# A change to a kernel

A Trainium2 kernel in raw Bass. Each change is traced through the code before it is run; then its result is given, and at the end why.

## The inputs

From the reference program:

~~~python
D_MODEL = 1024
BATCH = 1
SEQ = 1024
DEPTH = 1
DEC_BATCH = 8
DEC_SEQ = 8
PAST_LEN = 1024
PAGE_SIZE = 128
D_MIX = D_MODEL
H_DIFF = 4
QK_HEAD_DIM = D_MIX // 16
V_HEAD_DIM = 2 * QK_HEAD_DIM
DIFF_WIDTH = H_DIFF * V_HEAD_DIM
A_GROUPS = 4
A_WIDTH = D_MIX - DIFF_WIDTH
A_GROUP_DIM = A_WIDTH // A_GROUPS
CHUNK = 128
Q_COLS = H_DIFF * 2 * QK_HEAD_DIM
K_COLS = Q_COLS
V_COLS = DIFF_WIDTH
IN_COLS = Q_COLS + K_COLS + V_COLS + 2 * A_WIDTH
D_FF = 11 * D_MODEL // 4
CONV_W = 3
REL_BUCKETS = 32
REL_MAX_EXACT = REL_BUCKETS // 2
REL_MAX_DIST = 128
Q_BLOCK = 128
NORM_EPS = 1e-6
SUBLN_EPS = 1e-5
NEG_INF = -1e30
kernel_name = "hymba_diffattn_chunkmlp_convffn_step"
_drawn_inputs = setup_inputs
def setup_inputs(seed: int = 0) -> dict:
    key = jax.random.key(seed)
    ks = jax.random.split(key, 32)
    f = jnp.float32
    n_pages = PAST_LEN // PAGE_SIZE
    n_pool = (DEC_BATCH * n_pages * 5) // 4
    def nrm(k, shape, scale=1.0):
        return jax.random.normal(k, shape, f) * scale
    def gain(k, shape):
        return 1.0 + 0.05 * jax.random.normal(k, shape, f)
    page_table = jax.random.permutation(ks[5], n_pool)[:DEC_BATCH * n_pages]
    page_table = page_table.reshape(DEC_BATCH, n_pages).astype(jnp.int32)
    return {
        "x_prompt": nrm(ks[0], (BATCH, SEQ, D_MODEL)),
        "x_sample": nrm(ks[1], (DEC_BATCH, DEC_SEQ, D_MODEL)),
        "cache_k": nrm(ks[2], (DEPTH, n_pool, PAGE_SIZE, H_DIFF, 2 * QK_HEAD_DIM)),
        "cache_v": nrm(ks[3], (DEPTH, n_pool, PAGE_SIZE, H_DIFF, V_HEAD_DIM)),
        "state_conv": nrm(ks[4], (DEPTH, DEC_BATCH, CONV_W - 1, 2 * D_FF)),
        "page_table": page_table,
        "rel_bias": nrm(ks[6], (REL_BUCKETS, H_DIFF), 0.5),
        "norm_mix_pre": gain(ks[7], (DEPTH, D_MODEL)),
        "norm_mix_post": gain(ks[8], (DEPTH, D_MODEL)),
        "norm_ffn_pre": gain(ks[9], (DEPTH, D_MODEL)),
        "norm_ffn_post": gain(ks[10], (DEPTH, D_MODEL)),
        "w_in": nrm(ks[11], (DEPTH, D_MODEL, IN_COLS), D_MODEL ** -0.5),
        "lambda_q1": nrm(ks[12], (DEPTH, QK_HEAD_DIM), 0.1),
        "lambda_k1": nrm(ks[13], (DEPTH, QK_HEAD_DIM), 0.1),
        "lambda_q2": nrm(ks[14], (DEPTH, QK_HEAD_DIM), 0.1),
        "lambda_k2": nrm(ks[15], (DEPTH, QK_HEAD_DIM), 0.1),
        "subln_gain": gain(ks[16], (DEPTH, V_HEAD_DIM)),
        "sgu_ln_gain": gain(ks[17], (DEPTH, A_WIDTH)),
        "sgu_ln_bias": nrm(ks[18], (DEPTH, A_WIDTH), 0.02),
        "w_spatial": nrm(ks[19], (DEPTH, A_GROUPS, CHUNK, CHUNK), CHUNK ** -0.5),
        "b_spatial": 1.0 + nrm(ks[20], (DEPTH, A_GROUPS, CHUNK), 0.02),
        "w_out": nrm(ks[21], (DEPTH, D_MIX, D_MODEL), D_MIX ** -0.5),
        "w_up": nrm(ks[22], (DEPTH, D_MODEL, 2 * D_FF), D_MODEL ** -0.5),
        "conv_w": nrm(ks[23], (DEPTH, CONV_W, 2 * D_FF), CONV_W ** -0.5),
        "conv_b": nrm(ks[24], (DEPTH, 2 * D_FF), 0.02),
        "w_down": nrm(ks[25], (DEPTH, D_FF, D_MODEL), D_FF ** -0.5),
    }
def setup_inputs(seed=0):
    import zlib
    import numpy as np
    out = dict(_drawn_inputs(seed))
    spreads = {}
    factors = {'lambda_q2': 64.0,
     'sgu_ln_bias': 2.993,
     'b_spatial': 15.268,
     'conv_b': 3.468,
     'lambda_q1': 4.275,
     'subln_gain': 5.384}
    for name, (base, spread) in spreads.items():
        noise = np.random.default_rng([zlib.crc32(name.encode()), seed]).standard_normal(out[name].shape)
        drawn = base * np.exp(spread * noise) if base else spread * noise
        out[name] = __import__('jax').numpy.asarray(drawn.astype(out[name].dtype))
    for name, factor in factors.items():
        out[name] = (out[name] * factor).astype(out[name].dtype)
    return out
~~~

## The kernel

This version passes the check below. Parts that the changes do not touch are left out, as marked.

~~~python
import math
from contextlib import ExitStack
import numpy as np
import concourse.bass as bass
from concourse import mybir
ALU = mybir.AluOpType
ACT = mybir.ActivationFunctionType
AX = mybir.AxisListType
F32 = mybir.dt.float32
F32R = mybir.dt.float32r
I32 = mybir.dt.int32
P = 128
D = 1024
KD = D // P
SEQ = 1024
QB = SEQ // P
NB, DS = 8, 8
NS = NB * DS
NTOK = NS + SEQ
CW = 364
NPAD = 3 * CW
STEPS = SEQ // P + 1
H, DH, DV = 4, 64, 128
# ... lines 24 to 26 left out
AW = 512
# ... lines 28 to 46 left out
def bucket_lines():
    dist = 2 * P - 1 - np.arange(LINE)
    table = np.zeros((BUCKETS + 1, LINE), np.float32)
    for x, d in enumerate(dist):
# ... lines 51 to 63 left out
def build(nc, x_prompt, x_sample, cache_k, cache_v, state_conv, page_table, rel_bias,
# ... lines 65 to 72 left out
def _program(ctx, nc, x_prompt, x_sample, cache_k, cache_v, state_conv, page_table, rel_bias,
# ... lines 74 to 79 left out
    def at(name, offset, shape, dt=F32):
        return nc.alloc_sbuf_tensor_at(name, shape, dt, offset=BASE + offset)
    class Region:
        def __init__(self, start, end):
            self.at, self.end = start, end
        def put(self, name, shape, dt=F32):
            t = at(name, self.at, shape, dt)
            self.at += (int(np.prod(shape[1:])) * 4 + 31) // 32 * 32
            assert self.at <= self.end, (name, self.at, self.end)
            return t
    TOP = 212800
    ACT_BYTES = KD * NPAD * 4
    act_hi = at("act_hi", 0, [P, KD, NPAD], F32R)
    act_lo = at("act_lo", ACT_BYTES, [P, KD, NPAD], F32R)
    keep = Region(2 * ACT_BYTES, 2 * ACT_BYTES + 14000)
    ident = keep.put("ident", [P, P])
    far_min = keep.put("far_min", [P, 4, 2])
    pages = keep.put("pages", [1, NB * NPAGE], I32)
    keep.put("spare", [P, P - 8 - NB * NPAGE])
    gain = keep.put("gain", [P, D])
    sub_gain = keep.put("sub_gain", [P, DV])
    small = keep.put("small", [P, 256])
# ... lines 102 to 121 left out
    stat = keep.put("stat", [P, 128])
# ... lines 123 to 128 left out
    smp_nmax = stat[:, 60:64]
    smp_sum = stat[:, 64:68]
    smp_recip = stat[:, 68:72]
    smp_coef = stat[:, 72:76]
    s_ssq = stat[:, 80:88]
    s_mean = stat[:, 88:96]
    s_rstd = stat[:, 96:104]
    ssq2 = small[:, 180:189]
    rstd2 = small[:, 190:199]
    mean_sq2 = small[:, 200:209]
    ssq3 = small[:, 210:219]
    rstd3 = small[:, 220:229]
    mean_sq3 = small[:, 230:239]
    SCRATCH = keep.at
    scratch = keep.put("scratch", [P, 512])
# ... lines 144 to 151 stand in the diff
    proj = Region(R0, TOP)
    qT = proj.put("qT", [P, H, NTOK])
    kT = proj.put("kT", [P, H, NTOK])
    R1 = proj.at
# ... lines 156 to 161 stand in the diff
    w_hi = proj.put("w_hi", [P, 2, KD, GC], F32R)
    w_lo = proj.put("w_lo", [P, 2, KD, GC], F32R)
    norm = Region(R0, R1)
    x_in = norm.put("x_in", [P, 3, D])
    x_nrm = norm.put("x_nrm", [P, 2, D])
    junk = norm.put("junk", [P, D])
    ws_nat = norm.put("ws_nat", [P, AG, P])
    ws_bd = norm.put("ws_bd", [NS, AG, NS])
    gate = Region(proj.at, TOP)
    wsT = gate.put("wsT", [P, AG, P])
    wbT = gate.put("wbT", [NS, AG, NS])
    bs = gate.put("bs", [P, AG, P])
    bs_smp = gate.put("bs_smp", [P, AG, NB, DS])
    ln_g = gate.put("ln_g", [P, AW])
    ln_b = gate.put("ln_b", [P, AW])
    g_sum = gate.put("g_sum", [P, 2, AG, P])
    k_rows = gate.put("k_rows", [P, 2, AW])
    early = Region(R1, R2)
    rel_sb = early.put("rel_sb", [BUCKETS, H])
    rel_rep = early.put("rel_rep", [P, H, P])
    lines_sb = early.put("lines_sb", [P, LINE])
    line_out = early.put("line_out", [P, H, LINE])
    lam_in = early.put("lam_in", [P, 4, DH])
    lam_prod = early.put("lam_prod", [P, 2, DH])
    toeplitz = nc.dram_tensor("toeplitz", [H, P, LINE], F32)
    res = at("res", 0, [P, KD, NPAD])
    lo_place = Region(ACT_BYTES, 2 * ACT_BYTES)
    kt_a, kt_b, kt_mid = (lo_place.put(n, [P, 2, 4, 2, H, 32]) for n in ("kt_a", "kt_b", "kt_mid"))
    prob0 = lo_place.put("prob0", [P, 2, SEQ])
    s_prob0_late = lo_place.put("s_prob0_late", [P, 512])
    s_prob0 = at("s_prob0", 2 * ACT_BYTES + 1024, [P, 512])
    BIAS = TOP - 3 * H * 2 * P * 4
    bias = Region(BIAS, TOP)
    qp = bias.put("qp", [P, NB, H, 32])
    bias_sb = bias.put("bias_sb", [P, H, 4 * P])
    vpage0 = at("vpage0", R1, [P, NPAGE, 512])
    att = Region(R2, BIAS)
    kt_first = att.put("kt_first", [P, 2, 4, 2, H, 32])
    prob1 = att.put("prob1", [P, SEQ])
    AT_SB = att.at
    at_sb = att.put("at_sb", [P, 2, SEQ])
    o_nrm = att.put("o_nrm", [P, QB, DV])
    V1 = att.at
    vpage1 = att.put("vpage1", [P, NPAGE, 512])
    s_at = att.put("s_at", [P, NPAGE, NS])
    c_mat = att.put("c_mat", [P, 3, NS])
    own = att.put("own", [P, NB // 2, NS])
# ... lines 209 to 215 stand in the diff
    HEAD = NTOK * 4
    wo_place = [R0 + 4 * D * k for k in range(3)] + [R0 + H * HEAD + 4 * D * k for k in range(3)] + [R0 + 12 * D, R0 + H * HEAD + 12 * D]
    wo_raw = [at(f"wo_raw{k}", a, [P, D]) for k, a in enumerate(wo_place)]
    wo_lo = [at(f"wo_lo{k}", a, [P, D], F32R) for k, a in enumerate(wo_place)]
    gain_post = at("gain_post", BIAS + 4 * D, [P, D])
    gain2 = at("gain2", BIAS + 8 * D, [P, D])
    assert 12 * D <= 3 * HEAD and 16 * D <= H * HEAD
    prj = Region(R2 - STEPS * AW * 4, V1)
    wo_hi = prj.put("wo_hi", [P, KD, D], F32R)
    x_res = prj.put("x_res", [P, 2, D])
    prj = Region(R1, R2 - STEPS * AW * 4)
    y_nrm = prj.put("y_nrm", [P, 2, D])
    x_mid = prj.put("x_mid", [P, 2, D])
    s_sq = at("s_sq", S_SQ, [P, 512])
    prj = Region(V1, BIAS + 4 * D)
    x2_nrm = prj.put("x2_nrm", [P, 2, D])
    junk2 = prj.put("junk2", [P, D])
    KEEP_STATES = prj.at
# ... lines 234 to 236 left out
    conv_place = Region(prj.at, TOP)
    ffn = Region(R0, KEEP_STATES)
# ... lines 239 to 246 left out
    WU_AT = R2 - STEPS * AW * 4
# ... lines 248 to 252 left out
    h_sb = [ffn.put("h_gate", [P, NPAD]), at("h_up", SCRATCH, [P, NPAD])]
    g_hi = ffn.put("g_hi", [P, 2, NS + NTOK], F32R)
    g_lo = ffn.put("g_lo", [P, 2, SEQ], F32R)
    RAW_END = conv_place.at
    conv = conv_place.put("conv", [P, 2, NTOK])
    cp_nat = at("cp_nat", RAW_END + 4 * NTOK, [2 * JF, 2, P])
    G_HI, G_LO = 4 * (NS + NTOK), 4 * SEQ
    g2_hi = [at("g2_hi0", RAW_END - G_HI - G_LO, [P, NS + NTOK], F32R), at("g2_hi1", 0, [P, NS + NTOK], F32R)]
    g2_lo = [at("g2_lo0", RAW_END - G_LO, [P, SEQ], F32R), at("g2_lo1", G_HI, [P, SEQ], F32R)]
    wd2_hi = [at(f"wd2_hi{e}", WU_AT + 4 * D * e, [P, D], F32R) for e in range(2)]
    wd2_lo = [at(f"wd2_lo{e}", WU_AT + 4 * D * (2 + e), [P, D], F32R) for e in range(2)]
    PS = ctx.enter_context(nc.psum_tensor("PS", [P, 8, 512], F32))
    def sem(name):
        return ctx.enter_context(nc.semaphore(name))
# ... lines 267 to 271 left out
    slot_loaded = [sem(f"slot_loaded{i}") for i in range(3)]
# ... lines 273 to 285 left out
    job_ready = sem("job_ready")
# ... lines 287 to 301 left out
    gate_mul = sem("gate_mul")
    gated_kept = sem("gated_kept")
    sgu_stored = sem("sgu_stored")
# ... lines 305 to 335 left out
    GROUPS = [("va", 0), ("va", 1), ("u", 0), ("u", 1), ("k", 0), ("k", 1), ("q", 0), ("q", 1), ("v", 0), ("v", 1)]
    W_COL = {"va": AC, "u": UC, "k": KC, "q": QC, "v": VC}
    CHUNKS = [slice(CW * c, CW * (c + 1)) for c in range(3)]
    KEPT = [slice(CW * c, min(CW * (c + 1), NTOK)) for c in range(3)]
# ... lines 340 to 342 left out
    for g, (kind, half) in enumerate(GROUPS):
# ... lines 344 to 369 left out
    first_of = {}
    for n, job in enumerate(jobs):
        first_of.setdefault(job[1], n)
    last_k_took = max(took[n][1] for n, job in enumerate(jobs) if job[0] == "k")
    last_gate = max(n for n, job in enumerate(jobs) if job[0] == "gate")
    n_u_done = max(took[n][1] for n, job in enumerate(jobs) if job[0] == "u")
    NSTEP = H * QB
    OB = 4
    def width(i):
        return i % QB + 1 if i // QB < H - 1 else QB - i % QB
    def turns(i):
        return (width(i) + 3) // 4
    def turns_before(i):
        return sum(turns(j) for j in range(i))
# ... lines 384 to 395 left out
    JOINED = (QB, 2 * QB)
    PARTED = (4, QB + 4, 2 * QB + 4)
    def bank_user(i, b):
        return last_user(i - 1 if i - 1 in JOINED else i, b)
    def late_exponent(i):
        return i % 4 == 3 and i < 2 * QB + 4
    def wides_before(i):
        return sum(wide_step(j) for j in range(i))
    def score_from(i):
        return P if width(i) == 5 or i - 1 in JOINED else 512 if second_bank(i) else 0
    def score_cols(i, m):
        return PS[:, 2 * m:2 * m + 2, :].rearrange("p a b -> p (a b)")[:, score_from(i):score_from(i) + P * width(i)]
    def out_bank(i):
        return {NSTEP - 2: 1, NSTEP - 1: 2}.get(i, 6)
# ... lines 410 to 416 stand in the diff
    at_taken = sem("at_taken")
    sqk_ready = sem("sqk_ready")
    qp_ready = sem("qp_ready")
    pv_zero = sem("pv_zero")
    oscore_ready = sem("oscore_ready")
    own_biased = sem("own_biased")
    omax_ready = sem("omax_ready")
    oprob_ready = sem("oprob_ready")
    orows_ready = sem("orows_ready")
    oscaled_ready = sem("oscaled_ready")
    oturn_ready = sem("oturn_ready")
    wo_loaded = [sem(f"wo_loaded{i}") for i in range(2)]
    sscore_ready = sem("sscore_ready")
    smax_ready = sem("smax_ready")
# ... lines 431 to 489 left out
    cs_kept = sem("cs_kept")
    cs_stored = sem("cs_stored")
    fout_ready = sem("fout_ready")
    y_stored = sem("y_stored")
    OUT_BASE = 16 * len(GROUPS)
    UP_BASE = OUT_BASE
    def unit(u):
        return u // 4, u // 2 % 2, u % 2
    def page_index(u, p):
        pr, c, b2 = unit(u)
        return NPAGE * (2 * pr + b2) + 4 * c + p
    SMP_BANK, AT_BANK, PV_BANK, OWN_BANK = 7, 1, 3, 6
    OWN_AT = 2 * DV
    SMP_STEP = [9, 17, 28]
# ... lines 504 to 517 stand in the diff
            ring.append(("out", (i - 7) // OB))
            ring_taken.append((ot_taken, (i - 7) // OB + 1))
        if i >= 1:
            for t in range(turns_before(i - 1), turns_before(i)):
                ring.append(("turn", t))
                ring_taken.append((at_taken, t + 1))
    TILES = [7, 6, 5, 4, 3, 2, 1, 0, 8]
    WO_SPLIT = [3, 5, 4, 2, 1, 6, 7, 0]
    FIRST_K = [5, 4, 3, 2, 1, 6, 7, 0]
    PIECES = [slice(4, 6), slice(0, 4), slice(6, KD)]
    PIECE_OF = [1, 1, 1, 1, 0, 0, 2, 2]
    def ready_split(t, piece=0):
        return piece + 1 if t == 0 else t + 3
    LAST_TURNS = {("turn", turns_before(NSTEP - 2)): 1, ("turn", turns_before(NSTEP - 1)): 0}
    def ring_bank(kind, n):
        return LAST_TURNS.get((kind, n), 4 + ring.index((kind, n)) % 2)
# ... lines 534 to 544 left out
    x_next, next_gained = at("x_next", ACT_BYTES, [P, D]), at("next_gained", ACT_BYTES + 4 * D, [P, D])
# ... lines 546 to 562 left out
    def load_smp_bias(eng):
        eng.wait_ge(line_stored, 16)
        eng.wait_ge(const_ready, 5)
        for b2 in range(2):
            for h in range(H):
                for m in range(2):
                    r = 32 * h + 16 * b2 + 8 * m
                    base = h * P * LINE + P - 1
                    eng.dma_start(smp_bias[r:r + 8, 0:P], bass.AP(toeplitz, base, [[LINE - 1, 8], [1, P]])).then_inc(sbias_loaded, 16)
                    c = P + DS * (6 + b2)
                    eng.dma_start(smp_bias[r:r + 8, c:c + DS],
                                  bass.AP(toeplitz, base + P, [[LINE - 1, 8], [1, DS]])).then_inc(sbias_loaded, 16)
    def state_rows(states, q, n):
        return states[0].rearrange("b r (j c) -> j (b r) c", c=P)[8 * q:8 * q + n]
    def load_w(sp, p):
        kind, half = GROUPS[p // 2]
# ... lines 579 to 581 left out
    def act_split_w(act, g, halves=(0, 1)):
        for p in [2 * g + a for a in halves]:
            act.wait_ge(w_loaded[p % 2], 16 * (p // 2 + 1))
            if g >= 2:
                act.wait_ge(job_ready, first_of[g - 1])
# ... lines 587 to 594 left out
    def _(sp):
        for s in range(STEPS):
            if s >= 3:
                sp.wait_ge(nrm_ready, s - 2)
            sp.dma_start(x_in[0:rows(s), s % 3, :], x_tiles[s]).then_inc(slot_loaded[s % 3], 16)
# ... lines 600 to 604 left out
            if s == 2:
                sp.dma_start(pages[:], page_table.rearrange("b n -> (b n)").rearrange("(a n) -> a n", a=1)).then_inc(setup_loaded, 16)
                for i, lam in enumerate((lambda_q1, lambda_q2, lambda_k1, lambda_k2)):
                    sp.dma_start(lam_in[:, i, :], lam[0:1, :].to_broadcast([P, DH])).then_inc(setup_loaded, 16)
                sp.dma_start(sub_gain[:], subln_gain[0:1, :].to_broadcast([P, DV])).then_inc(setup_loaded, 16)
            if s == 4:
                for p in range(2, 4):
                    sp.wait_ge(w_lo_ready, p - 1)
                    load_w(sp, p)
            if s == 5:
                sp.dma_start(ws_nat[:], w_spatial[0].rearrange("g t s -> t g s")).then_inc(gate_loaded, 16)
                sp.wait_ge(const_ready, 6)
                for b in range(NB):
                    o = slice(DS * b, DS * (b + 1))
                    sp.dma_start(ws_bd[o, :, o], w_spatial[0, :, 0:DS, 0:DS].rearrange("g t s -> t g s")).then_inc(gate_loaded, 16)
                sp.dma_start(bs[:], b_spatial[0:1].to_broadcast([P, AG, P])).then_inc(gate_loaded, 16)
                sp.dma_start(ln_g[:], sgu_ln_gain[0:1, :].to_broadcast([P, AW])).then_inc(gate_loaded, 16)
                sp.dma_start(ln_b[:], sgu_ln_bias[0:1, :].to_broadcast([P, AW])).then_inc(gate_loaded, 16)
# ... lines 623 to 636 stand in the diff
            load_w(sp, p)
            if p % 2 == 1 and p // 2 - 2 < len(PAIR_SETS):
                for n in PAIR_SETS[p // 2 - 2]:
                    load_pair(n)
        load_smp_bias(sp)
        sp.dma_start(select_sb[:], select[:, :]).then_inc(sel_loaded, 16)
        sp.dma_start(gain_col, subln_gain.rearrange("a d -> d a")).then_inc(sel_loaded, 16)
        sp.wait_ge(gate_mul, STEPS)
        for i in range(2):
            sp.wait_ge(krow_stored[i], 16 * ((STEPS + 1 - i) // 2))
# ... lines 647 to 655 stand in the diff
                dst = kt[u][32 * j:32 * j + 32].rearrange("a n i p h t -> a (n i) (p h t)")
                sp.dma_start(dst, src).then_inc(kt_loaded[kt_place(u)], 16)
        def load_values(b):
            if b >= 2:
# ... lines 660 to 665 stand in the diff
        def load_w_out(ks):
# ... lines 667 to 674 stand in the diff
            if half == 1:
# ... lines 676 to 682 stand in the diff
            load_values(2 * pr)
            load_keys(4 * pr + 4)
            load_values(2 * pr + 1)
            load_keys(4 * pr + 5)
        sp.wait_ge(score_ready, 2 * QB * (H - 1))
        load_w_out(range(3))
        load_keys(2 * NB - 2)
        load_w_out(range(3, 6))
        load_keys(2 * NB - 1)
        load_values(NB - 2)
        sp.wait_ge(score_ready, 2 * NSTEP)
        load_w_out(range(6, KD))
        load_values(NB - 1)
        sp.wait_ge(nmax_ready, 2 * NSTEP)
        sp.dma_start(gain_post[:], norm_mix_post[0:1, :].to_broadcast([P, D])).then_inc(gain_loaded, 16)
# ... lines 698 to 728 left out
        def load_ffn(i, first, last):
            for t in range(2 if first else 0, 4):
                sp.wait_ge(wu_lo_ready, 4 * i + t - 1)
                c0 = (t % 2) * FF + P * (t // 2) + 2 * P * i
                src = w_up[0, :, bass.ds(c0, P)].rearrange("(k p) c -> p k c", p=P)
                sp.dma_start(wu_raw[:, t % 2], src).then_inc(w_loaded[t % 2], 16)
            for e in range(2):
                if not first:
                    sp.wait_ge(wd_lo_ready, 2 * i + e - 1)
                sp.dma_start(wd_raw[:, e, :], w_down[0, bass.ds(2 * P * i + P * e, P), :]).then_inc(wd_loaded[e], 16)
# ... lines 739 to 749 left out
        for j, q in enumerate(STATES_FIRST):
# ... lines 751 to 753 left out
        for j, q in enumerate(STATES_LAST):
# ... lines 755 to 764 left out
    def _(act):
        def take_job(n):
            kind, g, half, f, c = jobs[n]
            act.wait_ge(job_ready, n + 1)
            if kind == "va":
                nc.scalar.activation(va[0:rows(c), c, GC * half:GC * half + GC], PS[0:rows(c), bank_of[n], 0:GC],
                                     ACT.Gelu_apprx_tanh).then_inc(act_took, 1)
            elif kind == "u":
                act.wait_ge(line_stored, 16)
                act.wait_ge(lam_step, 3)
                w = KEPT[c].stop - KEPT[c].start
                nc.scalar.activation(uT[:, 2 * half + f, KEPT[c]], PS[:, bank_of[n], 0:w],
                                     ACT.Gelu_apprx_tanh).then_inc(act_took, 1)
            else:
                if c >= 2:
                    act.wait_ge(krow_stored[c % 2], 16 * (c // 2))
                nc.scalar.copy(k_rows[0:rows(c), c % 2, :], PS[0:rows(c), bank_of[n], :]).then_inc(act_took, 1)
                act.wait_ge(act_took, took[n][1])
                act.dma_start(k_out[c], k_rows[0:rows(c), c % 2, :]).then_inc(krow_stored[c % 2], 16)
# ... lines 784 to 790 stand in the diff
                src = PS[:, (2 * s + h) % 4, :].rearrange("p (k t) -> p k t", k=4)[:, :, 0:rows(s)]
                nc.scalar.copy(act_hi[:, 4 * h:4 * h + 4, cols(s)], src).then_inc(xt_hi_ready, 1)
        act.dma_start(rel_sb[:], rel_bias[:, :]).then_inc(line_loaded, 16)
        act.wait_ge(const_ready, 1)
        act.dma_start(lines_sb[0:BUCKETS + 1, :], lines[:, :]).then_inc(line_loaded, 16)
        act.wait_ge(const_ready, 4)
        nc.scalar.activation(stat[:, 104:105], neg_half, ACT.Square)
        for s in range(STEPS):
            act.wait_ge(slot_loaded[s % 3], 16 * (s // 3 + 1))
            if s >= 1:
                act.wait_ge(ssq_ready, s)
            nc.scalar.activation(junk[0:rows(s), :], x_in[0:rows(s), s % 3, :], ACT.Square,
                                 accum_out=ssq[0:rows(s), s:s + 1]).then_inc(ssq_ready, 1)
            if s >= 2:
                xt_hi(s - 1)
# ... lines 806 to 813 left out
                act_split_w(act, 1)
            if s == 4:
                act.wait_ge(line_taken, H)
                act.dma_start(bass.AP(toeplitz, 0, [[LINE, P], [P * LINE, H], [1, LINE]]), line_out[:]).then_inc(line_stored, 16)
        xt_hi(STEPS - 1)
        act.wait_ge(ws_turned, 1)
        nc.scalar.copy(wsT[:], PS[:, 2, :].rearrange("p (g t) -> p g t", g=AG)).then_inc(ws_taken, 1)
        act.wait_ge(ws_turned, 2)
        nc.scalar.copy(wbT[:], PS[0:NS, 3, 0:AG * NS].rearrange("p (g t) -> p g t", g=AG)).then_inc(ws_taken, 1)
        for n in range(STEPS - 3, STEPS):
            take_job(n)
        split = 1
        for n, (kind, g, half, f, c) in enumerate(jobs):
            if g > split - 1 and g + 1 < len(GROUPS) and g + 1 > split:
                split = g + 1
# ... lines 829 to 838 stand in the diff
        nc.scalar.activation(lam_exp, lam_sum, ACT.Exp).then_inc(lam_exp_ready, 1)
        def exponent(i, m):
            act.wait_ge(nmax_ready, 2 * i + m + 1)
            if m == 0 and i >= 2:
                act.wait_ge(turn_ready, turns_before(i - 1))
            if m == 1 and i >= 1:
                act.wait_ge(mix_ready, i)
            w = P * width(i)
            dst = prob0[:, i % 2, 0:w] if m == 0 else prob1[:, 0:w]
            nc.scalar.activation(dst, score_cols(i, m), ACT.Exp, scale=-1.0, bias=nmax[:, i % 4, m:m + 1],
                                 accum_out=prob_sum[:, i % 4, m:m + 1]).then_inc(prob_ready, 1)
        def take_turned(i):
            for t in range(turns(i)):
                at_turn = turns_before(i) + t
                act.wait_ge(turn_ready, at_turn + 1)
# ... lines 854 to 892 left out
        def split_ahead(t, piece=0):
            if t == 0 and piece == 0:
                act.wait_ge(gated_kept, AG)
                act.wait_ge(sscore_ready, 2 * (2 * NB - 2) + 2)
                act.wait_ge(turn_ready, turns_before(NSTEP - 3))
            if t == 0 and piece == 1:
                act.wait_ge(sscore_ready, 4 * NB)
# ... lines 900 to 915 left out
        def split_w_out(k):
# ... lines 917 to 921 left out
            elif k < 6:
                act.wait_ge(sscore_ready, 2)
# ... lines 924 to 927 left out
        act.wait_ge(job_ready, len(jobs))
        exponent(0, 0)
        exponent(0, 1)
        for i in range(NSTEP):
# ... lines 932 to 955 left out
            if i in SMP_STEP:
                smp_take(SMP_STEP.index(i))
# ... lines 958 to 1089 left out
        for j, q in enumerate(STATES_FIRST):
# ... lines 1091 to 1099 left out
        for t, pos in enumerate(NORM_POS[:STEPS - 1]):
# ... lines 1101 to 1111 left out
        for p, (bank, cs) in enumerate(LAST_PIECES):
# ... lines 1113 to 1115 left out
        for j, q in enumerate(STATES_LAST):
# ... lines 1117 to 1121 left out
        for p, (bank, cs) in enumerate(LAST_PIECES):
# ... lines 1123 to 1126 left out
    def _(pool):
# ... lines 1128 to 1137 left out
        def root(src, dst, i, n, scale, eps, done_sem):
            nc.gpsimd.tensor_scalar(mean_sq[0:n, i:i + 1], src, scale, eps, ALU.mult, ALU.add).then_inc(pool_step, 1)
            own_step(pool, pool_step)
            nc.gpsimd.tensor_tensor(dst, mean_sq[0:n, i:i + 1], neg_half[0:n], ALU.pow).then_inc(done_sem, 1)
# ... lines 1142 to 1148 left out
        for i, w in enumerate((wsT, wbT)):
# ... lines 1150 to 1162 left out
        pool.dma_start(sgu_v_sample[0].rearrange("b t c -> (b t) c"), va[0:NS, STEPS - 1, :]).then_inc(sgu_stored, 16)
        pool.wait_ge(sgu_stored, 16)
        pool.wait_ge(gate_mul, STEPS)
# ... lines 1166 to 1169 left out
        pool.wait_ge(job_ready, len(jobs))
# ... lines 1171 to 1180 left out
        pool.wait_ge(sscore_ready, 4 * NB)
        pool.wait_ge(turn_ready, turns_before(NSTEP))
        nc.gpsimd.memset(act_lo[:, :, NTOK:].bitcast(F32), 0.0).then_inc(pad_zero, 1)
        def root2(src, mean, dst, t, src_sem, n, done_sem):
# ... lines 1185 to 1188 left out
            nc.gpsimd.tensor_tensor(dst[0:r, c], mean[0:r, c], neg_half[0:r], ALU.pow).then_inc(done_sem, 1)
# ... lines 1190 to 1201 left out
        def ffn_pool(i, first, last):
# ... lines 1203 to 1206 left out
            nc.gpsimd.tensor_copy(cwi[:], cw[:, :, :, bass.ds(2 * i, 2)]).then_inc(cwi_ready, 1)
            for half in range(2):
                nc.gpsimd.tensor_copy(hsw[:, half, :, :, 0:2], stT[:, bass.ds(JF * half + 2 * i, 2)]).then_inc(hsp_ready, 1)
# ... lines 1210 to 1212 left out
        def keep_states(i):
            for half in range(2):
                nc.gpsimd.tensor_copy(stT[:, bass.ds(JF * half + 2 * i, 2)], hsw[:, half, :, :, DS:]).then_inc(cs_kept, 1)
                nc.gpsimd.tensor_copy(cpT[:, bass.ds(JF * half + 2 * i, 2)], cpw[:, half]).then_inc(cs_kept, 1)
# ... lines 1217 to 1225 left out
        for t, pos in enumerate(NORM_POS[:STEPS - 1]):
# ... lines 1227 to 1243 left out
    def _(dve):
        def bias_tables():
# ... lines 1246 to 1248 left out
            for h in range(H):
# ... lines 1250 to 1287 left out
                dve_split_w(dve, 0, (1,))
            if s == 1:
                take_line(2)
            if s == 2:
                take_line(3)
                lam_tables()
            if s == 8:
                dve_split_w(dve, 1)
        xt_lo(STEPS - 1)
        split = 1
        def layer_stats(s):
            r = rows(s)
            dve.wait_ge(act_took, STEPS + s + 1)
            nc.vector.bn_stats(ln_stats[0:r, 8 * s:8 * s + 6], va[0:r, s, :]).then_inc(dve_step, 1)
            own_step(dve, dve_step)
# ... lines 1303 to 1313 stand in the diff
            dve.wait_ge(ln_rstd_ready, s + 1)
            nc.vector.tensor_scalar(va[0:r, s, :], va[0:r, s, :], ln_mv[0:r, s, 0:1], ln_rstd[0:r, s:s + 1],
                                    ALU.subtract, ALU.mult).then_inc(vc_ready, 1)
        def far_max(i, m):
            dve.wait_ge(first_ready, 2 * wides_before(i) + m + 1)
            nc.vector.tensor_reduce(far_min[:, i % 4, m:m + 1], score_cols(i, m)[:, 0:edge(i)], AX.X, ALU.min).then_inc(far_ready, 1)
        def near_max(i, m):
            h, w = i // QB, P * width(i)
            dve.wait_ge(score_ready, 2 * (i + 1 if i in JOINED else i) + m + 1)
            if wide_step(i):
                dve.wait_ge(far_ready, 2 * wides_before(i) + m + 1)
            c = edge(i) if wide_step(i) else 0
            near = score_cols(i, m)[:, c:w]
            nc.vector.tensor_tensor_reduce(near, near, bias_sb[:, h, 4 * P - (w - c):4 * P], 1.0,
                                           far_min[:, i % 4, m:m + 1] if wide_step(i) else -NEG, ALU.add, ALU.min,
# ... lines 1329 to 1347 left out
        def place_queries():
            dve.wait_ge(qp_zero, 1)
            dve.wait_ge(sqk_ready, 2)
            for b2 in range(2):
                for m in range(2):
                    d = slice(DH * m, DH * m + DH)
                    dst = qp[d].rearrange("p (r b) h c -> p r b h c", b=2)[:, :, b2, :, 16 * b2 + DS * m:16 * b2 + DS * m + DS]
                    src = sq[d].rearrange("p h (r b q) -> p r b h q", b=2, q=DS)[:, :, b2]
                    nc.vector.tensor_copy(dst, src).then_inc(qp_ready, 1)
# ... lines 1357 to 1366 left out
        def smp_softmax(pr, c):
            dve.wait_ge(sscore_ready, 8 * pr + 4 * c + 4)
# ... lines 1369 to 1421 left out
        def split_w_out(k):
            dve.wait_ge(wo_hi_ready, WO_SPLIT.index(k) + 1)
# ... lines 1424 to 1427 left out
            dve.wait_ge(lam_step, 4)
            nc.vector.tensor_tensor(neg_lam, lam_dif, lam_exp[:, 0:1], ALU.subtract).then_inc(lam_ready, 1)
            place_queries()
            dve.wait_ge(sel_loaded, 32)
            dve.wait_ge(lam_ready, 1)
            nc.vector.scalar_tensor_tensor(row_coef, select_sb[:, 65:66], neg_lam, select_sb[:, 64:65],
                                           ALU.mult, ALU.add).then_inc(rowcoef_step, 1)
            nc.vector.tensor_scalar(gain_col, gain_col, 1.0 - LAM_INIT, None, ALU.mult).then_inc(rowcoef_step, 1)
            dve.wait_ge(bias_loaded, 16)
            dve.wait_ge(bias_zero, 1)
            for i in range(2):
                for m in range(2):
                    near_max(i, m)
        for n, (kind, g, half, f, c) in enumerate(jobs):
# ... lines 1442 to 1457 stand in the diff
            if kind in ("q", "k"):
                w = KEPT[c].stop - KEPT[c].start
                dst = (qT if kind == "q" else kT)[:, 2 * half + f, KEPT[c]]
                if kind == "q":
                    nc.vector.tensor_scalar(dst, PS[:, bank_of[n], 0:w], -DH ** -0.5, None, ALU.mult).then_inc(dve_took, 1)
                else:
                    nc.vector.tensor_copy(dst, PS[:, bank_of[n], 0:w]).then_inc(dve_took, 1)
            elif kind == "gate":
                s, w = c, rows(c)
                b_of = bs[:] if s < STEPS - 1 else bs_smp[:].rearrange("p g b t -> p g (b t)")
                if s == 0:
                    dve.wait_ge(act_took, n_u_done)
                    dve.wait_ge(gate_loaded, 16 * (4 + NB))
                    dve.wait_ge(bs_ready, NB)
                if s >= 2:
                    dve.wait_ge(gate_mul, s - 1)
                ps = PS[:, bank_of[n], :].rearrange("p (g t) -> p g t", g=AG)[:, :, 0:w]
                nc.vector.tensor_tensor(g_sum[:, s % 2, :, 0:w], ps, b_of, ALU.add).then_inc(dve_took, 1)
                dve.wait_ge(dve_took, took[n][1])
                nc.vector.tensor_tensor(uT[:, :, cols(s)], g_sum[:, s % 2, :, 0:w], uT[:, :, cols(s)],
                                        ALU.mult).then_inc(gate_mul, 1)
            else:
                r = rows(c)
                vh = slice(GC * half, GC * half + GC)
                if c == 0 and half == 0:
                    dve.wait_ge(job_ready, last_gate + 1)
                    dve.wait_ge(sgu_stored, 16)
                nc.vector.tensor_copy(v_all[0:r, c, vh], PS[0:r, bank_of[n], 0:GC]).then_inc(dve_took, 1)
# ... lines 1486 to 1492 stand in the diff
                if wide_step(i):
                    far_max(i, 0)
                    far_max(i, 1)
                else:
                    near_max(i, 0)
            if i == 3:
                out_norm(i - 3)
            if i >= 1:
                mix(i - 1)
            if i == 1:
                own_max()
            if i in ZERO_STEP and i >= 28:
                zero_values()
            if i == NSTEP - 3:
# ... lines 1507 to 1526 left out
            if i - 1 in SMP_STEP:
                take_rows(SMP_STEP.index(i - 1))
# ... lines 1529 to 1548 left out
        def x2_lo(t):
            for h in range(2):
                dve.wait_ge(xt_hi_ready, 2 * STEPS + 2 * t + h + 1)
                src = PS[:, turn_bank(t, h), :].rearrange("p (k t) -> p k t", k=4)[:, :, 0:rows(t)]
                dst = cols(TILES[t])
                nc.vector.tensor_tensor(act_lo[:, 4 * h:4 * h + 4, dst], src, act_hi[:, 4 * h:4 * h + 4, dst].bitcast(F32),
# ... lines 1555 to 1559 left out
        for t in range(STEPS):
# ... lines 1561 to 1593 left out
            if t == 2:
                for g in range(2):
                    dve.wait_ge(oturn_ready, g + 1)
                    src = PS[:, 1 + g, :].rearrange("p (b h c) -> p h b c", b=4, h=H)[:, :, :, 0:DS]
                    dst = res[:, 0:H, 4 * DS * g:4 * DS * g + 4 * DS].rearrange("p h (b q) -> p h b q", b=4)
                    nc.vector.tensor_scalar(dst, src, gain_col, None, ALU.mult).then_inc(sout_ready, 1)
# ... lines 1600 to 1612 left out
        def add_down(base, n):
            t, half = n // 2, n % 2
            dve.wait_ge(down_ready, base + n + 1)
            dst = y_acc[:, t, 512 * half:512 * half + 512]
            nc.vector.tensor_tensor(dst, dst, PS[:, 6 + half, :], ALU.add).then_inc(ybank_free, 1)
# ... lines 1618 to 1719 left out
        def last_add(t, half):
            s, n = LAST_TILES[t], 2 * t + half
            dve.wait_ge(down_ready, SHARES + n + 1)
            dst = y_acc[:, s, 512 * half:512 * half + 512]
            nc.vector.tensor_tensor(dst, dst, PS[:, LAST_BANK[t % 4] + half, :], ALU.add).then_inc(ybank_free, 1)
        def last_piece(p):
            bank, cs = LAST_PIECES[p]
            dve.wait_ge(down_ready, SHARES + 2 * (STEPS - 1) + p + 1)
            dst = y_acc[:, STEPS - 2, cs]
            nc.vector.tensor_tensor(dst, dst, PS[:, bank, 0:cs.stop - cs.start], ALU.add).then_inc(ybank_free, 1)
# ... lines 1730 to 1744 left out
        def fold_sample():
            dve.wait_ge(half_moved, 16)
            dve.wait_ge(ybank_free, SHARES + 2 + 2)
            dst = y_acc[0:NS, STEPS - 1, :]
            nc.vector.tensor_tensor(dst, dst, y_fold, ALU.add).then_inc(half_added, 1)
# ... lines 1750 to 1790 left out
    def _(pe):
# ... lines 1792 to 1797 left out
        def project(n):
            kind, g, half, f, c = jobs[n]
            if n == first_of[g]:
# ... lines 1801 to 1806 left out
            if kind == "krow":
                if c == 0:
                    pe.wait_ge(dve_took, last_k_took)
                for h in range(H):
# ... lines 1811 to 1819 left out
            else:
# ... lines 1821 to 1828 left out
                for i, (lhs, rhs) in enumerate(pairs):
# ... lines 1830 to 1833 left out
            mm.then_inc(job_ready, 1)
# ... lines 1835 to 1860 left out
        for i, (w, n) in enumerate(((ws_nat, P), (ws_bd, NS))):
# ... lines 1862 to 1866 left out
        def scores(i, only=None):
# ... lines 1868 to 1874 left out
            for j, (c, e) in enumerate(parts):
# ... lines 1876 to 1893 left out
        def ring_free(kind, n):
            at_fill = ring.index((kind, n))
# ... lines 1896 to 1924 left out
                bank = 0
            first = min(width(OB * g), width(OB * g + OB - 1))
            for i in range(OB * g, OB * g + OB):
                c0 = P * (width(i) - first)
                mm = nc.tensor.transpose(PS[:, bank, c0:c0 + P], o_nrm[:, i % QB, :], ident[:])
            mm.then_inc(ot_ready, 1)
        def own_scores():
            pe.wait_ge(qp_ready, 4)
            for pr in range(NB // 2):
                for b2 in range(2):
                    for h in range(H):
                        mm = nc.tensor.matmul(PS[32 * h:32 * h + 32, OWN_BANK, NS * pr:NS * pr + NS], qp[:, 2 * pr + b2, h, :], sk[:, h, :],
                                              start=(b2 == 0), stop=(b2 == 1))
            mm.then_inc(oscore_ready, 1)
        def smp_scores(j):
# ... lines 1940 to 1946 stand in the diff
                out = PS[32 * h:32 * h + 32, SMP_BANK, ks].rearrange("r (p i t) -> r i p t", p=2, t=32)
                mm = nc.tensor.matmul(out, qp[:, 2 * pr + b2, h, :], kt[u][:, j % 2, :, :, h, :],
                                      start=(j % 4 == 0), stop=(j % 4 == 3))
            mm.then_inc(sscore_ready, 1)
        def smp_turn(pr):
            pe.wait_ge(cmat_ready, 3 * pr + 3)
            for p in range(NPAGE):
                mm = nc.tensor.matmul(PS[:, AT_BANK, NS * p:NS * p + NS], s_prob[pr][p // 4][:, P * (p % 4):P * (p % 4) + P], c_mat[:, p // 4, :],
                                      start=True, stop=True)
            mm.then_inc(sat_ready, 1)
            pe.wait_ge(pv_zero, pr + 1)
            nc.tensor.matmul(PS[0:NS, PV_BANK, OWN_AT:OWN_AT + NS], own[:, pr, :], c_mat[:, 2, :], start=True, stop=True).then_inc(sat_ready, 1)
        def smp_weigh(b):
            pr, b2 = b // 2, b % 2
# ... lines 1961 to 1963 left out
            for p in range(NPAGE):
                for h in range(H):
# ... lines 1966 to 1968 left out
            for h in range(H):
# ... lines 1970 to 1973 left out
        for i in range(NSTEP):
# ... lines 1975 to 1982 left out
            if i in SMP_STEP:
                smp_turn(SMP_STEP.index(i))
            if i - 1 in SMP_STEP:
                smp_weigh(2 * SMP_STEP.index(i - 1) + 1)
# ... lines 1987 to 2002 left out
            if i in SMP_STEP:
                smp_weigh(2 * SMP_STEP.index(i))
# ... lines 2005 to 2026 left out
        def out_products(t, k, first, last):
            parts = ((act_hi, wo_hi[:, k]), (act_hi, wo_lo[k]), (act_lo, wo_hi[:, k]))[:3 if t < STEPS - 1 else 2]
            for half in range(2):
                for j, (a, w) in enumerate(parts):
# ... lines 2031 to 2033 left out
        for t in range(STEPS):
# ... lines 2035 to 2038 left out
            for j, k in enumerate(FIRST_K if t == 0 else range(KD)):
# ... lines 2040 to 2042 left out
                if t == 0:
                    pe.wait_ge(wo_lo_ready, WO_SPLIT.index(k) + 1)
# ... lines 2045 to 2081 left out
        def up_chunk(half, c):
            parts = [(a, b, k) for k in range(KD) for a, b in ((wu_hi, act_hi), (wu_hi, act_lo), (wu_lo, act_hi))]
            for j, (a, b, k) in enumerate(parts):
# ... lines 2085 to 2099 left out
        def ffn_pe(i, first, last):
            for t in range(4):
# ... lines 2102 to 2111 left out
                if last and t == 3:
                    pe.wait_ge(cs_kept, 4 * (NIT - 1))
                    pe.wait_ge(ybank_free, SHARES + 2)
                    for j, q in enumerate(STATES_FIRST):
# ... lines 2116 to 2131 left out
        def down_share(i):
# ... lines 2133 to 2135 left out
            for n in range(YJ):
# ... lines 2137 to 2139 left out
                for j, (g, w, e) in enumerate(parts):
# ... lines 2141 to 2149 left out
        def share_before(t, half):
            for j, (g, w, e) in enumerate(down_parts(LAST_TILES[t])):
                nc.tensor.matmul(PS[:, LAST_BANK[t % 4] + half, :], g, w[:, e, 512 * half:512 * half + 512], start=(j == 0), stop=False)
        def share_last(t, half):
            for e in range(2):
# ... lines 2155 to 2163 left out
                for j, (g, w) in enumerate(parts):
# ... lines 2165 to 2191 left out
        for bank, cs in LAST_PIECES:
            pe.wait_ge(ybank_free, SHARES + 2 + PIECE_FREE[bank])
            whole = [(g, w[:, e], e) for g, w, e in down_parts(STEPS - 2)] + [(g, w, e) for e in range(2) for g, w in last_parts(STEPS - 2, e)]
            for j, (g, w, e) in enumerate(whole):
# ... lines 2196 to 2199 left out
        for j, q in enumerate(STATES_LAST):
# ... lines 2201 to 2204 left out
_INS = ["x_prompt", "x_sample", "cache_k", "cache_v", "state_conv", "page_table", "rel_bias",
# ... lines 2206 to 2208 left out
_OUTS = [(1, SEQ, D), (NB, DS, D), (1, 1, SEQ, H, 2 * DH), (1, 1, SEQ, H, DV), (1, 1, 2, 2 * FF),
         (1, NB, DS, H, 2 * DH), (1, NB, DS, H, DV), (1, NB, 2, 2 * FF), (1, NB, DS, AW)]
def kernel(**inputs):
# ... lines 2212 to 2223 left out
    for i, shape in enumerate(_OUTS):
# ... lines 2225 to 2228 left out
~~~

## The check

Each version is built for the chip and then run in the instruction-level simulator with its race detector on. The run must end, and the outputs must be finite and agree with the reference within bounds. A version can fail by a data race, a semaphore race, a deadlock, NaN or inf, wrong values, a read of memory that it has not written, or a refusal by the build. The simulator fills memory that was never written with NaN and refuses most reads of bytes that still belong to an earlier tile.

## Change 1, to the kernel above

~~~diff
--- before.py
+++ after.py
@@ -144,8 +144,7 @@
     v_smp = keep.put("v_smp", [P, AW])
     smp_bias = keep.put("smp_bias", [P, P + 14 * DS])
     select_sb = keep.put("select_sb", [P, 66])
-    k_tok = [at("k_tok0", 2 * ACT_BYTES + 1024, [P, 2, 512]), at("k_tok1", SCRATCH, [P, 2, 512]),
-             at("k_tok2", keep.at, [P, 2, 512])]
+    k_turned = [at("k_turned0", 2 * ACT_BYTES + 1024, [P, 2 * 512]), at("k_turned1", SCRATCH, [P, 2 * 512])]
     keys_t = nc.dram_tensor("keys_t", [4 * NB, 4, 32, 4, 2 * H * 32], F32)
     sq, sk = (at(n, 2 * ACT_BYTES + 1024 + 1024 * i, [P, H, NS]) for i, n in enumerate(("sq", "sk")))
     R0 = keep.at
@@ -156,6 +155,7 @@
     uT = proj.put("uT", [P, AG, NTOK])
     va = proj.put("va", [P, STEPS, AW])
     R2 = proj.at
+    k_tok = [at(f"k_tok{i}", a + 4096 * (i % 3), [P, 2, 512]) for i, a in enumerate(3 * [R0] + 3 * [R2 - STEPS * AW * 4])]
     v_all = at("v_all", R2 - STEPS * AW * 4, [P, STEPS, AW])
     GC = 256
     w_raw = proj.put("w_raw", [P, 2, 4, GC])
@@ -209,7 +209,7 @@
     s_own = att.put("s_own", [NS, NS])
     S_SQ = att.at
     s_prob1 = att.put("s_prob1", [P, 512])
-    kt = [kt_first] + [kt_a, kt_mid, kt_b] * 5
+    kt = [kt_first, at("kt_second", V1, [P, 2, 4, 2, H, 32])] + [kt_a, kt_mid, kt_b] * 5
     vpage = [vpage0, vpage1]
     s_prob = [[s_prob0, s_prob1], [s_prob0, s_prob1], [s_prob0_late, s_prob1], [s_prob0, s_prob1]]
     o_rows = [scratch, at("o_rows1", 2 * ACT_BYTES + 3072, [P, 512])]
@@ -410,7 +410,7 @@
     sbias_loaded = sem("sbias_loaded")
     sel_loaded = sem("sel_loaded")
     ktok_turned = sem("ktok_turned")
-    ktok_stored = sem("ktok_stored")
+    ktok_stored = [sem(f"ktok_stored{i}") for i in range(2)]
     kt_loaded = [sem(f"kt_loaded{i}") for i in range(3)]
     vp_loaded = [sem(f"vp_loaded{i}") for i in range(2)]
     qp_zero = sem("qp_zero")
@@ -504,14 +504,18 @@
     ZERO_STEP = [8, 16, 28, 32]
     NPAIR = NB * NPAGE // 2
     PAIR_SETS = [range(0, 5), range(5, 10), range(10, 15), range(15, 20), range(20, 25), range(25, 29), range(29, 32)]
-    TOK_OF = [2 * (n % 2) if n < 25 else 0 for n in range(NPAIR)]
+    NQ_PAIR = 25
+    TOK_OF = [n % 3 if n < NQ_PAIR else 3 + (n - NQ_PAIR) % 3 for n in range(NPAIR)]
     def jobs_of(g):
         return [n for n, job in enumerate(jobs) if job[1] == g]
     PAIR_AT = [jobs_of(k + 1)[j * len(jobs_of(k + 1)) // len(pairs)] for k, pairs in enumerate(PAIR_SETS) for j in range(len(pairs))]
-    def tok_uses(n):
-        return TOK_OF[:n].count(TOK_OF[n])
+    NORM_AT = [first_of[2] + 1 + s for s in range(STEPS + 1)]
+    def slot_count(n):
+        return 48 + 32 * (sum(b % 3 == TOK_OF[n] % 3 for b in TOK_OF[:n]) + 1)
     def kt_place(u):
-        return max(u - 1, 0) % 3
+        return (u - 2) % 3 if u >= 2 else u
+    def kt_count(u):
+        return 64 * (sum(kt_place(v) == kt_place(u) for v in range(u)) + 1)
     ring, ring_taken = [], []
     for i in range(NSTEP + 1):
         if i < NSTEP and i % OB == 3 and i >= 7:
@@ -623,14 +627,17 @@
         n_pool = cache_k.shape[1]
         def load_pair(n):
             b = TOK_OF[n]
-            if tok_uses(n):
-                sp.wait_ge(ktok_turned, max(m for m in range(n) if TOK_OF[m] == b) + 1)
-            else:
+            if n == 0:
                 sp.wait_ge(nrm_ready, STEPS)
+            if n == NQ_PAIR:
+                sp.wait_ge(gate_mul, STEPS)
+                sp.wait_ge(sgu_stored, 16)
+            if n >= 3:
+                sp.wait_ge(ktok_turned, n - 2)
             for a in range(2):
                 at_page = page_index(n // 2, 2 * (n % 2) + a)
                 page = sp.value_load(pages[0:1, at_page:at_page + 1], min_val=0, max_val=n_pool - 1)
-                sp.dma_start(k_tok[b][:, a, :], cache_k[0, bass.ds(page, 1)].rearrange("a t h d -> t (a h d)")).then_inc(slot_loaded[b], 16)
+                sp.dma_start(k_tok[b][:, a, :], cache_k[0, bass.ds(page, 1)].rearrange("a t h d -> t (a h d)")).then_inc(slot_loaded[b % 3], 16)
         sp.wait_ge(setup_loaded, 16 * 6)
         for p in range(4, 2 * len(GROUPS)):
             sp.wait_ge(w_lo_ready, p - 1)
@@ -647,9 +654,9 @@
         skewed = bass.AP(toeplitz, P - 1, [[LINE - 1, P], [P * LINE, H], [1, 2 * P]])
         sp.dma_start(bias_sb[:, :, 2 * P:], skewed).then_inc(bias_loaded, 16)
         def load_keys(u):
-            if u == 1:
-                sp.wait_ge(kt_loaded[0], 64)
-            if u >= 4:
+            if u in (2, 3):
+                sp.wait_ge(kt_loaded[u - 2], 64)
+            if u >= 5:
                 sp.wait_ge(sscore_ready, 2 * (u - 3) + 2)
             for j in range(4):
                 src = bass.AP(keys_t, (2 * u * 4 * 32 * 4 + j) * 256, [[4 * 256, 32], [32 * 4 * 256, 8], [1, 256]])
@@ -660,6 +667,8 @@
                 sp.wait_ge(pv_ready, b - 1)
             elif b == 0:
                 sp.wait_ge(gated_kept, AG)
+            else:
+                sp.wait_ge(sscore_ready, 4)
             for p in range(NPAGE):
                 page = sp.value_load(pages[0:1, NPAGE * b + p:NPAGE * b + p + 1], min_val=0, max_val=n_pool - 1)
                 sp.dma_start(vpage[b % 2][:, p, :], cache_v[0, bass.ds(page, 1)].rearrange("a t h d -> t (a h d)")).then_inc(vp_loaded[b % 2], 16)
@@ -667,8 +676,11 @@
             for k in ks:
                 sp.dma_start(wo_raw[k][:], w_out[0, P * k:P * k + P, :]).then_inc(wo_loaded[k // 6], 16)
         sp.wait_ge(w_lo_ready, 2 * len(GROUPS))
-        sp.wait_ge(ktok_stored, 16 * NPAIR)
+        for i in range(2):
+            sp.wait_ge(ktok_stored[i], 16 * NPAIR // 2)
         load_keys(0)
+        sp.wait_ge(job_ready, first_of[len(GROUPS) - 1])
+        load_keys(1)
         v_jobs = [n for n, job in enumerate(jobs) if job[0] == "v"]
         for i, n in enumerate(v_jobs):
             kind, g, half, f, s = jobs[n]
@@ -676,7 +688,6 @@
                 sp.wait_ge(*took[n])
                 sp.dma_start(v_out[s], v_all[0:rows(s), s, :]).then_inc(rows_stored, 16)
         sp.wait_ge(job_ready, len(jobs))
-        load_keys(1)
         for pr in range(NB // 2 - 1):
             load_keys(4 * pr + 2)
             load_keys(4 * pr + 3)
@@ -784,7 +795,7 @@
         def store_pair(n):
             act.wait_ge(ktok_turned, n + 1)
             dst = keys_t[n].rearrange("i d j c -> (i d) (j c)")
-            act.dma_start(dst, k_tok[1][:].rearrange("p a c -> p (a c)")).then_inc(ktok_stored, 16)
+            act.dma_start(dst, k_turned[n % 2][:]).then_inc(ktok_stored[n % 2], 16)
         def xt_hi(s):
             for h in range(2):
                 act.wait_ge(xt_ready, 2 * s + h + 1)
@@ -829,10 +840,11 @@
                 act_split_w(act, split)
             if kind in ON_ACT and n >= STEPS:
                 take_job(n)
-            if n in PAIR_AT:
-                store_pair(PAIR_AT.index(n))
+            if n - 1 in PAIR_AT:
+                store_pair(PAIR_AT.index(n - 1))
         last_q_took = max(took[n][1] for n, job in enumerate(jobs) if job[0] == "q")
         act.wait_ge(dve_took, last_q_took)
+        act.wait_ge(ktok_stored[0], 16 * NPAIR // 2)
         nc.scalar.activation(sq[:], qT[:, :, 0:NS], ACT.Copy, scale=-1.0).then_inc(sqk_ready, 1)
         nc.scalar.copy(sk[:], kT[:, :, 0:NS]).then_inc(sqk_ready, 1)
         act.wait_ge(lam_step, 3)
@@ -1303,11 +1315,11 @@
             nc.vector.bn_aggr(ln_mv[0:r, s, :], ln_stats[0:r, 8 * s:8 * s + 6]).then_inc(mv_ready, 1)
         def turn_pair(n):
             b = TOK_OF[n]
-            dve.wait_ge(slot_loaded[b], 48 + 32 * (tok_uses(n) + 1))
-            if n >= 1:
-                dve.wait_ge(ktok_stored, 16 * n)
+            dve.wait_ge(slot_loaded[b % 3], slot_count(n))
+            if n >= 2:
+                dve.wait_ge(ktok_stored[n % 2], 16 * (n // 2))
             blocks = k_tok[b][:].rearrange("p a (h j c) -> p j (a h) c", h=H, c=32)
-            turned = k_tok[1][:].rearrange("p a c -> p (a c)").rearrange("p (j n t) -> p j n t", j=4, t=32)
+            turned = k_turned[n % 2][:].rearrange("p (j n t) -> p j n t", j=4, t=32)
             nc.vector.transpose(turned, blocks).then_inc(ktok_turned, 1)
         def center(s):
             r = rows(s)
@@ -1442,16 +1454,16 @@
             if g > split - 1 and g + 1 < len(GROUPS) and g + 1 > split:
                 split = g + 1
                 dve_split_w(dve, split)
-                if g == 2:
-                    for s in range(STEPS):
-                        layer_stats(s)
-                        if s >= 1:
-                            center(s - 1)
-                    center(STEPS - 1)
             if n == len(jobs) - 1:
                 ahead()
             if n in PAIR_AT:
                 turn_pair(PAIR_AT.index(n))
+            if n in NORM_AT:
+                s = NORM_AT.index(n)
+                if s < STEPS:
+                    layer_stats(s)
+                if s >= 1:
+                    center(s - 1)
             if kind in ON_ACT:
                 continue
             dve.wait_ge(job_ready, n + 1)
@@ -1486,7 +1498,7 @@
                 if c == STEPS - 1:
                     dve.wait_ge(dve_took, took[n][1])
                     if half == 0:
-                        dve.wait_ge(ktok_stored, 16 * NPAIR)
+                        dve.wait_ge(ktok_stored[1], 16 * NPAIR // 2)
                     nc.vector.tensor_copy(v_smp[0:NS, vh], v_all[0:NS, c, vh]).then_inc(v_kept, 1)
         for i in range(NSTEP):
             if i >= 2 and early(i):
@@ -1940,7 +1952,7 @@
             u = j // 2
             pr, c, b2 = unit(u)
             ks = slice(2 * P * (j % 2), 2 * P * (j % 2) + 2 * P)
-            pe.wait_ge(kt_loaded[kt_place(u)], 64 * ((u - 1) // 3 + 1 + (kt_place(u) == 0)))
+            pe.wait_ge(kt_loaded[kt_place(u)], kt_count(u))
             if b2 == 0 and u >= 2:
                 pe.wait_ge(sprob_ready, u // 2)
             for h in range(H):
~~~

### Trace

1. The diff, hunk by hunk.
 - `k_tok` loses its keep-region places. `k_turned` [P, 1024] x2 appears at `2 * ACT_BYTES + 1024` and at `SCRATCH`.
 - `k_tok` becomes six buffers: three from `R0`, three from the base of `va`.
 - `kt` gains `kt_second` at `V1`.
 - `ktok_stored` becomes two semaphores.
 - `TOK_OF`, `NORM_AT`, `slot_count`, `kt_place` and `kt_count` are new or changed.
 - `load_pair` has new waits and uses `slot_loaded[b % 3]`.
 - `load_keys`, `load_values(1)` and the place of `load_keys(1)` change.
 - `store_pair` moves one job later. The wait before `sq`, `turn_pair`, the spread of `layer_stats`/`center`, the `v_smp` wait and the PE wait in `smp_scores` change.

2. Addresses of `k_turned`. `ACT_BYTES` is 34944. The keep region puts 512+32+256+224 = 1024 bytes before `gain`, so `k_turned0` is exactly the 4096 bytes of `gain`. `k_turned1` covers `scratch` (2048) and `v_smp` (2048). Is `gain` still read? Pair 0 is loaded only after `nrm_ready` reaches STEPS, and DVE turns it only after that load. `v_smp` is written after `ktok_stored[1]` reaches 256, and 16 odd pairs times 16 is 256. `sq`/`sk` sit in `k_turned0`, and ACT now waits `ktok_stored[0]` at 256. Both close.

3. `k_tok` 0 to 2 take 12288 bytes at `R0`, exactly the three `x_in` slots and inside `qT` (17408 bytes). The x loads use `nrm_ready` s-2 as the release of a slot, so `nrm_ready` STEPS frees all three. `qT` is written in groups 6 and 7. Pairs 0 to 24 are turned in groups 1 to 5, and before DVE writes `qT` it waits for ACT's `w_hi` copies of group 7, which ACT makes after waiting for turn 24. `k_tok` 3 to 5 take 12288 of `va`'s 18432 bytes. Pair 25 waits `gate_mul` STEPS and `sgu_stored` 16, which cover the gate reads and the store. The v copies of group 8 follow the turns of groups 6 and 7, since DVE first waits for ACT's `w_hi` copies of group 9, which ACT makes after waiting for turn 31. The bytes are covered.

4. `k_turned` rotation. `turn_pair(n)` waits `ktok_stored[n % 2]` at 16*(n//2). Pair 2 waits 16 on semaphore 0, pair 17 waits 128 on semaphore 1, pair 31 waits 240. Store n starts only after turn n, which follows store n-2, so each semaphore has one store in flight. ACT issues store j one job after `PAIR_AT[j]`, by the time DVE needs it two pairs later. With six jobs and five pairs the offsets are 0,1,2,3,4, so no index repeats. No cycle appears.

5. Weight loads against pair loads. Set 0 follows p=5; `load_pair(4)` waits `ktok_turned` 2, reached in group 1. Set 1 follows p=7, and pair 9 waits for 7 turns, all reachable in group 2, while group 3's weights are already loaded. Pair 28 waits 26, and pair 25 is turned at the first job of group 6, before group 8's weights are needed. These waits alone form no cycle. The `gate_mul` wait needs every gate job to precede group 6 on DVE; the lines that place them are left out.

6. `slot_loaded`. Three x loads leave 48 in each semaphore. `slot_count(0)` is 80. Up to pair 24, pair n waits `ktok_turned` n-2, so pair n-3, the last user of both slot and semaphore, has been turned. For pair 3 that is 1, for pair 24 it is 22.

7. Does the distance of three survive the change of place at pair 25? `TOK_OF[24]` = 24 % 3 = 0. `TOK_OF[25]` = 3, and 3 % 3 = 0. Both use `slot_loaded[0]`. Pair 25 waits `ktok_turned` at 23, which means pairs 0 to 22 are turned; pair 24 may still be loading. The count before pair 24 is 48+32*8 = 304, so `slot_count(24)` is 336 and `slot_count(25)` is 368. The data buffers differ, but increments of pair 25 could meet the wait for 336. The Trainium skill's DMA page warns of this: two DMAs in flight on one semaphore can let a wait pass before the first has landed.

8. Does another wait before load 25 order it after turn 24? Set 5 follows p=15, whose wait is `w_lo_ready` 14, the split of group 6. DVE does that split on entering group 5, before turns 20 to 24. `sgu_stored` comes from a pool DMA of `va`, not tied to turn 24. `gate_mul` STEPS orders it only if the last gate job follows `PAIR_AT[24]`, at four fifths of group 5. Gates need only the u groups (2 and 3) and the centres, so they may come sooner. The job list is left out. The suspicion stays open and likely.

9. Pair 26 uses semaphore 1; the last user is pair 22, and it waits 24 turns. Pair 27 uses semaphore 2; the last user is pair 23, and it waits 25 turns. From 28 on the distance is three again. Only the pair 24/25 seam is exposed.

10. `NORM_AT` spans `first_of[2]+1` to `first_of[2]+10`. `layer_stats(s)` waits `act_took` STEPS+s+1, met by the 18 va jobs already queued on ACT. `center(s-1)` follows the next tile's statistics as before. u jobs are taken by ACT, so DVE reaches all ten places without depending on gates, if these come after that span.

11. `kt_second`. `w_raw` is 8192 bytes from `R2`, `w_hi` 16384, then `w_lo`. `V1` = R2+8192+4096+8192+4096 = R2+24576, so `kt_second` is `w_lo` slot 0. Group 8 is the last to use slot 0, and `job_ready` >= `first_of[9]` means its matmuls are done; group 9 uses slot 1. `kt_first` is exactly `w_raw`, released by `w_lo_ready` 20. Both close.

12. `kt` counts. Units 0, 2, 5 use semaphore 0 with 64, 128, 192; units 1, 3, 6 use semaphore 1. Loads 2 and 3 first wait 64 on theirs. Load 5 waits `sscore_ready` 6, unit 2's end. Unit 4 is the first user of semaphore 2. `kt` has 17 entries for 16 units. `load_values(1)` overwrites `kt_second` only after `sscore_ready` 4, when unit 1 has been scored. `load_keys(2)` still follows `job_ready` of all jobs, so `act_lo` is free.

13. Weighing. The key buffers, the store rotation and the overlays close. The one weak place is the shared `slot_loaded[0]` for pairs 24 and 25, where the explicit turn wait is one short and only an unseen gate position could rescue it. A gate at or after group 6 would instead give a hang. The forecast is a semaphore race at that seam, with a real chance that `gate_mul` orders it and the version passes.

Verdict before the run: it fails with a semaphore race (chance of passing: 43 in 100).

### Result

The version failed with a semaphore race.

~~~text
SemaphoreRace: DVE (I-4535) waits for semaphore $102 slot_loaded0 >= 336, which can be met by SP (I-951) (incremented it to 320), SP (I-965) (incremented it to 336) and also by SP (I-986) (incremented it to 352), SP (I-1000) (incremented it to 368): on hardware the wait may pass after either.
~~~

## Trying a fix

Steps 7 and 8 found it. The DVE wait for `slot_loaded0` at 336 is `slot_count(24)`; SP's 320 and 336 are pair 24's pages, 352 and 368 are pair 25's. Load 25 must wait for turn 24, a `ktok_turned` count of 25, not 23.

~~~diff
--- before.py
+++ after.py
@@ -631,4 +631,5 @@
                 sp.wait_ge(nrm_ready, STEPS)
             if n == NQ_PAIR:
+                sp.wait_ge(ktok_turned, NQ_PAIR)
                 sp.wait_ge(gate_mul, STEPS)
                 sp.wait_ge(sgu_stored, 16)
~~~

Turn 24 follows the wait for 336, so both increments of pair 25 now come after it. Pairs 26 and 27 already wait for turns 22 and 23. Turn 24 belongs to group 5, and the weights of groups 6 and 7 are issued before load 25, so the longer wait should close no cycle. The unseen gate positions and the new overlays could still hide a second fault, which keeps the chance below certainty. Chance of passing: 83 in 100.

The patched version failed with a data race.

~~~text
RaceCondition: Single-core race (core 0)
WRITE(act_lo_50) without proper synchronization with prior op WRITE(kt_mid_103) that updates kt_loaded1 to 336, but this WRITE only waited on kt_loaded1 >= 320. The prior op is SDMA packets on HWDGE queue of SP (qSPDynamicHW) engines 0,1,2,3,4,5,6,7,8,9,10,11,12,13,14,15 (#270 on engine 0).
Prior Instruction I-2005 :  SP DMACopy wait:S[sscore_ready]>=26 out=[dt.float32@kt_mid_103_set:[[2048, 32], [256, 8], [1, 256]]] in=[dt.float32@keys_t_set+3932160:[[1024, 32], [32768, 8], [1, 256]]] queue=qSPDynamicHW mode=Copy oob_is_err=True cce_op=AluOpType.bypass single_packet=False ant_dge_precooked=True  update:S[kt_loaded1]+=16
Current Instruction I-3196 : ACT TensorCopy wait:S[turn_ready]>=45 out=[dt.float32r@act_lo_50_set+5328:[[8736, 128], [1092, 2], [1, 128]]] in=[dt.float32@res_100_set+5328:[[8736, 128], [1092, 2], [1, 128]]]  update:S[ahead_ready]++1
~~~

### A second try, on top of the first

The seam at pair 24 is cured; a fault it hid now shows. SP's I-2005 is the first DMA of `load_keys(15)`: its wait is 26 and 336 its `kt_loaded1` value. ACT's I-3196 writes `act_lo` from element 5328, which is 4 * 1092 + 960: group 4, tile 7, so `split_ahead(0, 0)`. Its byte 21312 lies in `kt_mid`, bytes 16384 to 24576. That piece waits `sscore_ready` 30, the end of unit 14. Before change 1, unit 14 used `kt_mid` and unit 15 `kt_b`. The longer prefix in `kt` moved unit 15 to `kt_mid`. The last unit must leave `kt_mid`: the order a, b, mid gives units 13, 14, 15 the buffers mid, a, b. Raising ACT's wait to 32 could instead deadlock PE and ACT.

~~~diff
--- before.py
+++ after.py
@@ -210,5 +210,5 @@
     S_SQ = att.at
     s_prob1 = att.put("s_prob1", [P, 512])
-    kt = [kt_first, at("kt_second", V1, [P, 2, 4, 2, H, 32])] + [kt_a, kt_mid, kt_b] * 5
+    kt = [kt_first, at("kt_second", V1, [P, 2, 4, 2, H, 32])] + [kt_a, kt_b, kt_mid] * 5
     vpage = [vpage0, vpage1]
     s_prob = [[s_prob0, s_prob1], [s_prob0, s_prob1], [s_prob0_late, s_prob1], [s_prob0, s_prob1]]
~~~

Unit 13 is then the last in `kt_mid`, and the wait for 30 covers it. Piece 1 reaches `kt_a` and `kt_b`, and its wait for 32 covers units 14 and 15. Each buffer keeps one semaphore and a distance of three, so counts and reuse waits stay. The remaining risk is a left-out writer of `act_lo` that needs `kt_a` free after unit 13, or another overlay hidden so far. Chance of passing: 85 in 100.

The patched version passed the check.

The run confirms both repairs together; `kt_b` before `kt_mid` was never run without the pair 25 wait, nor was the patched version run on a chip. The patch cures both faults. It gives up the overlap of load 25 with turn 24. "The last unit must leave `kt_mid`" is too strong: a wait for 32 would also give that order, and its deadlock was a guess at left-out lines. The write that was named `split_ahead(0, 0)` is left out too, but the message's `turn_ready` 45 is the printed `turns_before(NSTEP - 3)`, and its two groups are `PIECES[0]`.

## Why change 1 failed

The rule for `slot_loaded` is that a count wait is safe only if an uncounted increment is ordered after the wait or after the increments it counts. Pair 25's increments had neither order. Before the change, pairs 25 to 31 stayed on buffer 0, and each load waited for the turn of that buffer's last pair.

The second fault follows the rule for overlaid memory: a new writer has to be ordered after the last use of those bytes, here by a wait. The wait for unit 14 protected `kt_mid` while unit 14 was its last tenant; the change gave it a later one.

A chip would be exposed to the first fault too: the Trainium skill's DMA page says that with two DMAs in flight on one semaphore, a wait can pass on the later one's early engine increments before the earlier has landed. DVE could then transpose stale keys.

The trace in hindsight. The forecast was right, and for the right cause. Step 7 decided it: "pair 24 may still be loading". Step 9 rightly found pairs 26 and 27 safe. Step 13 miscounts the seam: the turn wait is two short, not one, since load 25 waits for 23 turns and needs 25.

One conclusion of step 13 is also not sound: it says that the key buffers close, but step 12 checked only when `act_lo` becomes free for them, not when it is taken back. The run after the first try shows the second fault there, which the semaphore race had hidden. The printed lines gave enough to suspect it: the new length of the list's front part in `kt`, the overlay of `kt_mid` on `act_lo`, and the waits in `split_ahead`, although the write itself is left out.

Step 8 left open whether `gate_mul` STEPS orders load 25 after turn 24; that rested on the left-out job list. The result settles it: no such order was found. Step 5's gate doubt, and step 10's condition that the gates come after the span, also rested on that list; the patched version, which keeps those lines, ran to its end without a hang.

To carry over. When buffers are renumbered part-way while semaphores are shared between them, check across the seam that the last user of each semaphore is still as far back as the release wait assumes, or that something else gives the order, even where the data buffers differ. When a rotation shifts, recount also which buffer its last users hold, and check the waits of whatever overwrites those bytes next.
